# A change to a kernel

A Trainium2 kernel in Tile. Each change is traced through the code before it is run; then its result is given, and at the end why.

## The inputs

From the reference program:

~~~python
D_MODEL = 1024
BATCH = 1
SEQ = 1024
DEPTH = 2
N_META = 16
CHUNK = 64
N_PAD = (-N_META) % CHUNK
DN_HEADS = 4
DN_HEAD_DIM = 128
DN_WIDTH = DN_HEADS * DN_HEAD_DIM
SC_GROUPS = 4
SC_WIDTH = D_MODEL - DN_WIDTH
MIX_WIDTH = DN_WIDTH + SC_WIDTH
DN_CONV = 3
SC_CONV = 3
D_FF = ((-(-8 * D_MODEL // 3) + 255) // 256) * 256
RMS_EPS = 1e-6
L2_EPS = 1e-6
IN_SIZES = (3 * DN_WIDTH, DN_WIDTH, 2 * DN_HEADS, 2 * DN_HEADS, SC_WIDTH, SC_WIDTH, SC_WIDTH)
IN_WIDTH = 4 * DN_WIDTH + 4 * DN_HEADS + 3 * SC_WIDTH
kernel_name = "hymba_gdn_shortconv_encoder"
_drawn_inputs = setup_inputs
def setup_inputs(seed: int = 0) -> dict:
    key = jax.random.key(seed)
    ks = jax.random.split(key, 16)
    f32 = jnp.float32
    x = jax.random.normal(ks[0], (BATCH, SEQ, D_MODEL), f32)
    meta_tokens = jax.random.normal(ks[1], (N_META, D_MODEL), f32)
    norm1_w = 1.0 + 0.01 * jax.random.normal(ks[2], (DEPTH, D_MODEL), f32)
    w_in = jax.random.normal(ks[3], (DEPTH, D_MODEL, IN_WIDTH), f32) * D_MODEL ** -0.5
    conv_qkv_w = jax.random.normal(ks[4], (DEPTH, DN_CONV, 3 * DN_WIDTH), f32) * DN_CONV ** -0.5
    a_log = jnp.log(jax.random.uniform(ks[5], (DEPTH, 2, DN_HEADS), f32, minval=1.0, maxval=16.0))
    dt = jnp.exp(jax.random.uniform(ks[6], (DEPTH, 2, DN_HEADS), f32,
                                    minval=math.log(1e-3), maxval=math.log(1e-1)))
    dt_bias = dt + jnp.log(-jnp.expm1(-dt))
    dn_norm_w = 1.0 + 0.01 * jax.random.normal(ks[7], (DEPTH, DN_HEAD_DIM), f32)
    sc_conv_w = jax.random.normal(ks[8], (DEPTH, SC_CONV, SC_WIDTH), f32) * SC_CONV ** -0.5
    w_out = jax.random.normal(ks[9], (DEPTH, MIX_WIDTH, D_MODEL), f32) * MIX_WIDTH ** -0.5
    norm2_w = 1.0 + 0.01 * jax.random.normal(ks[10], (DEPTH, D_MODEL), f32)
    w_gate_up = jax.random.normal(ks[11], (DEPTH, D_MODEL, 2 * D_FF), f32) * D_MODEL ** -0.5
    w_down = jax.random.normal(ks[12], (DEPTH, D_FF, D_MODEL), f32) * D_FF ** -0.5
    final_norm_w = 1.0 + 0.01 * jax.random.normal(ks[13], (D_MODEL,), f32)
    return {"x": x, "meta_tokens": meta_tokens, "norm1_w": norm1_w, "w_in": w_in,
            "conv_qkv_w": conv_qkv_w, "a_log": a_log, "dt_bias": dt_bias,
            "dn_norm_w": dn_norm_w, "sc_conv_w": sc_conv_w, "w_out": w_out,
            "norm2_w": norm2_w, "w_gate_up": w_gate_up, "w_down": w_down,
            "final_norm_w": final_norm_w}
def setup_inputs(seed=0):
    import zlib
    import numpy as np
    out = dict(_drawn_inputs(seed))
    spreads = {}
    factors = {'meta_tokens': 2.865,
     'norm1_w': 3.116,
     'dn_norm_w': 8.0,
     'norm2_w': 6.153,
     'final_norm_w': 5.486}
    for name, (base, spread) in spreads.items():
        noise = np.random.default_rng([zlib.crc32(name.encode()), seed]).standard_normal(out[name].shape)
        drawn = base * np.exp(spread * noise) if base else spread * noise
        out[name] = __import__('jax').numpy.asarray(drawn.astype(out[name].dtype))
    for name, factor in factors.items():
        out[name] = (out[name] * factor).astype(out[name].dtype)
    return out
~~~

## The kernel

This version passes the check below. Parts that the changes do not touch are left out, as marked.

~~~python
from contextlib import ExitStack
import concourse.bass as bass
import concourse.tile as tile
from concourse import mybir
from concourse._compat import with_exitstack
F32 = mybir.dt.float32
F32R = mybir.dt.float32r
BF16 = mybir.dt.bfloat16
AF = mybir.ActivationFunctionType
ALU = mybir.AluOpType
DEPTH = 2
D = 1024
KT = 8
NMETA = 16
L = 1040
H = 4
HD = 128
FT = 22
# ... lines 19 to 32 left out
def trunk(ctx: ExitStack, tc: tile.TileContext, xT, w_in, w_ba, w_out, w_gu, w_dn,
          par_d, alog_d, dtb_d, cst_d, eye_d, out):
    nc = tc.nc
    sb = ctx.enter_context(tc.tile_pool(name="sb", bufs=1))
# ... lines 37 to 45 left out
    def row(tag, dt=F32, bufs=1):
        return sb.tile([128, L], dt, tag=tag, bufs=bufs, name=nm(tag))
    def t2k(tag):
        return sb.tile([128, 4, 128], F32, tag="ck2", bufs=5, name=nm(tag))
# ... lines 50 to 68 left out
    mm = nc.tensor.matmul
    act = nc.scalar.activation
    tt = nc.vector.tensor_tensor
    stt = nc.vector.scalar_tensor_tensor
    ts = nc.vector.tensor_scalar
    ptt = nc.gpsimd.tensor_tensor
    dma = nc.sync.dma_start
    adma = nc.scalar.dma_start
    qdma = nc.gpsimd.dma_start
    par = sb.tile([128, P_W], F32, name="par")
    dma(par, par_d)
    ones = sb.tile([128, 128], F32, name="ones")
    nc.vector.memset(ones, 1.0)
    epsc = sb.tile([128, 1], F32, name="epsc")
    act(out=epsc, in_=ones[:, 0:1], func=AF.Copy, scale=EPS)
# ... lines 84 to 118 left out
    def dense(ws, xs, chunks, evac, pool=None, order=None):
        K = len(xs)
        banks = {}
        def part(c, ks):
# ... lines 123 to 130 left out
            for k in ks:
                (wh, wl), (xh, xl) = ws[k], xs[k]
                seen[0] += 1
                mm(ps[:, :n], wh, xh[:, n0:n1], start=(seen[0] == 1), stop=False)
                mm(ps[:, :n], wh, xl[:, n0:n1], start=False, stop=False)
                last_mm[0] = mm(ps[:, :n], wl, xh[:, n0:n1], start=False, stop=(seen[0] == K))
# ... lines 137 to 164 left out
    def split_scaled(h, wcol, xh, xl):
        act(out=xh, in_=h, func=AF.Copy, scale=wcol)
        return stt(out=xl, in0=h, scalar=wcol, in1=xh.bitcast(F32), op0=ALU.mult, op1=ALU.subtract)
    def add_sq(h, ss, first, add=nc.vector.tensor_tensor, dve=False, prev=None):
        if first:
# ... lines 170 to 177 left out
    cols = {}
    def finish_rstd(ss, chunks):
        for j, (n0, n1) in enumerate(chunks):
            n = n1 - n0
            ps = bank("abb"[j])
            mm(ps[:, :n], ones, ss[:, n0:n1], start=True, stop=True)
            act(out=ss[:, n0:n1], in_=ps[:, :n], func=AF.Sqrt, scale=1.0 / D, bias=cols["eps"])
            nc.vector.reciprocal(out=ss[:, n0:n1], in_=ss[:, n0:n1])
    def finish_bc(ss, n0, n1, dst, ps=None, r=None):
        e = (n1 - n0) // 4
        sums = ps is None
        ps = bank("a") if sums else ps
        for j in range(4 if sums else 0):
            mm(ps[32 * j:32 * j + 32, 0:e], ones[:, 0:32], ss[:, n0 + e * j:n0 + e * j + e], start=True, stop=True, skip_group_check=True)
        r = (c4k("r") if r is None else r)[:, 0:e]
        act(out=r, in_=ps[:, 0:e], func=AF.Sqrt, scale=1.0 / D, bias=cols["eps"])
        nc.vector.reciprocal(out=r, in_=r)
# ... lines 195 to 199 left out
    S = [(("a0", "a1", "a2"), "a3"), (("b0", "b1", "b2"), "b3")]
    def new_x(tags):
        (t0, t1, t2), r = tags
        A, B, C = big(t0, F32R), big(t1, F32R), big(t2, F32R)
# ... lines 204 to 212 left out
    for _ in range(11):
        mm(pw[:, 0:128], ones, ones, start=True, stop=True)
# ... lines 215 to 218 left out
    for j, (n0, n1) in enumerate(FULL):
# ... lines 220 to 228 left out
        if j == 0:
            hi, lo = (p1t[:, r, 0:1024].rearrange("p (k m) -> p k m", k=8) for r in (1, 2))
            for k0 in (0, 4):
                wsplit(w_in[0, 5, :, k0:k0 + 4, :], hi[:, k0:k0 + 4, :], lo[:, k0:k0 + 4, :], t2k("rw"))
# ... lines 233 to 236 left out
    def first_sums():
        for i in range(4):
# ... lines 239 to 245 left out
            for j in range(4):
                mm(fps[32 * j:32 * j + 32, 0:260], ones[:, 0:32], sqs[i][:, 260 * j:260 * j + 260], start=(i == 0), stop=(i == 3), skip_group_check=True)
        finish_bc(ss, 0, L, dram.tile([4, 260], F32, name=nm("rsd")), fps)
# ... lines 249 to 259 left out
    tt(out=sel2, in0=ident[:, 0:16], in1=ident[:, 32:48], op=ALU.add)
    for j in (2, 3):
        tt(out=sel2, in0=sel2, in1=ident[:, 32 * j:32 * j + 16], op=ALU.add)
    dma(misc, cst_d[:, C_MISC:C_MISC + 1])
    mask16 = misc[:, 0:1]
    cols["eps"] = epsc
# ... lines 266 to 269 left out
    hsrc = xT
    for l in range(DEPTH):
# ... lines 272 to 294 left out
        def conv(src, dst, wc, prev=None, o=0):
            after(act(out=dst[:, o:L], in_=src[:, o:L], func=AF.Copy, scale=pcol(wc + 1)), prev)
# ... lines 297 to 314 left out
        hrows = hv if l == 0 else hr
# ... lines 316 to 319 left out
        def gate_rows():
            for (n0, n1) in FULL:
                ps = pacc()
                for k in range(KT):
                    j = k % 4
                    mm(ps[32 * j:32 * j + 32, :n1 - n0], wb[:, k, :], hrows[k][:, n0:n1], start=(k < 4), stop=(k > 3), skip_group_check=True)
                act(out=bat[:, n0:n1], in_=ps[:, :n1 - n0], func=AF.Copy)
        def gates():
            tt(out=bat, in0=bat, in1=rstd, op=ALU.mult)
            ps = bank("b")
            for c in range(9):
                s0 = 0 if c == 0 else 16 + 128 * (c - 1)
                mm(ps[:, c * 16:(c + 1) * 16], bat[:, s0:s0 + 128], sel2, start=True, stop=True)
# ... lines 333 to 338 left out
            sv = [scr[:, 144 * i:144 * i + 144] for i in range(4)]
            psv = ps[:, 0:144].rearrange("p (c q e) -> p c q e", c=9, q=2)
            for d in range(2):
                tt(out=sv[0][:, 36 * d:36 * d + 36].rearrange("p (c h) -> p c h", c=9), in0=psv[:, :, 1, 4 * d:4 * d + 4],
                   in1=dtb[:, l, 4 * d:4 * d + 4].unsqueeze(1).to_broadcast([128, 9, 4]), op=ALU.add)
                ts(out=sv[0][:, 72 + 36 * d:108 + 36 * d].rearrange("p (c h) -> p c h", c=9), in0=psv[:, :, 0, 4 * d:4 * d + 4], scalar1=-1.0, scalar2=None, op0=ALU.mult)
            act(out=sv[1], in_=sv[0], func=AF.Abs)
            act(out=sv[1], in_=sv[1], func=AF.Exp, scale=-1.0)
            ts(out=sv[2], in0=sv[1], scalar1=2.0, scalar2=None, op0=ALU.add)
            nc.vector.reciprocal(out=sv[2], in_=sv[2])
            tt(out=sv[1], in0=sv[1], in1=sv[2], op=ALU.mult)
            tt(out=sv[2], in0=sv[1], in1=sv[1], op=ALU.mult)
            ts(out=sv[3], in0=sv[2], scalar1=1.0 / 17.0, scalar2=None, op0=ALU.mult)
            for q in (15, 13, 11, 9, 7, 5, 3):
                stt(out=sv[3], in0=sv[3], scalar=1.0 / q, in1=sv[2], op0=ALU.add, op1=ALU.mult)
            stt(out=sv[3], in0=sv[3], scalar=1.0, in1=sv[1], op0=ALU.add, op1=ALU.mult)
            ts(out=sv[0], in0=sv[0], scalar1=0.0, scalar2=None, op0=ALU.max)
            stt(out=sv[0], in0=sv[3], scalar=2.0, in1=sv[0], op0=ALU.mult, op1=ALU.add)
# ... lines 357 to 359 left out
            for d in range(2):
                tt(out=g[:, d], in0=sv[0][:, 36 * d:36 * d + 36].rearrange("p (c h) -> p c h", c=9),
# ... lines 362 to 364 left out
            for d in range(2):
                mm(psG[:, 36 * d:36 * d + 36], (utri, ltri)[d], fl(g)[:, 36 * d:36 * d + 36], start=True, stop=True)
            mm(psG[:, 72:144], ones, fl(g), start=True, stop=True)
# ... lines 368 to 374 left out
            tt(out=fl(nGb), in0=fl(negG), in1=sv[0][:, 72:144], op=ALU.subtract)
# ... lines 376 to 386 left out
        def normalise(dst, l2, r):
            r4 = row(Y[1] + "f")[:, 0:260]
            act(out=r4, in_=l2[:, 0:260], func=AF.Sqrt, scale=1.0, bias=epsc)
            nc.vector.reciprocal(out=r4, in_=r4)
            for h in range(H):
                qdma(rnd[r + h].rearrange("(a c) -> a c", a=4), r4.rearrange("(a b) c -> a b c", b=32)[:, h, :])
            for h in range(H):
                bc = c4k("bc")
                qdma(bc, rnd[r + h].partition_broadcast(128))
                tt(out=dst[:, h, :], in0=dst[:, h, :], in1=bc, op=ALU.mult)
        def k_out(c, prev):
# ... lines 398 to 403 left out
            kt = t2k("kt")
            act(out=kt[0:n].rearrange("p a b -> p (a b)"), in_=ps[0:n], func=AF.Copy)
            adma(vkd[c, 0:n, 1, :], kt[0:n].rearrange("p a b -> p (a b)"))
# ... lines 407 to 427 left out
        def chunk_g(c):
# ... lines 429 to 437 left out
            adma(gr[0:n, 0:nd, :, 0:n], gd[c, 0:nd, :, 0:n].partition_broadcast(n))
# ... lines 439 to 441 left out
            act(out=gr[0:n, 0:nd, :, 0:n], in_=gr[0:n, 0:nd, :, 0:n], func=AF.Exp, scale=-1.0)
            if c > 0:
                adma(dtd[c].rearrange("d p x -> p d x"), gr.rearrange("p d h i -> p d (h i)"))
            elif not last:
                for d in ds:
                    adma(dtd[c, d].rearrange("p (h i) -> p h i", h=4)[0:n, :, 0:n], gr[0:n, d, :, 0:n])
        def chunk_p(c):
            n, s0 = span(c)
            kk = bank("b").rearrange("p (h i) -> p h i", h=4)
            for h in range(H):
                end = mm(kk[:, h, 0:n], KTt[:, h, s0:s0 + 128], KTt[:, h, s0:s0 + n], start=True, stop=True)
                if h == 0:
                    after(end, last_mm[0])
            k_out(c, end)
            for d in (dirs0 if c == 0 else (0, 1)):
                gr = ptm[c % 4][:, d]
                P0 = t2k("p0")[0:16, :, 0:16] if c == 0 else None
                dst = P0 if c == 0 else Pv[d][:, 4 * c - 4:4 * c, :]
                tt(out=dst, in0=kk[0:n, :, 0:n], in1=gr[0:n, :, 0:n], op=ALU.mult)
                if c == 0:
                    dma(m0d[d, 0].rearrange("h j i -> j h i"), P0)
                    def meta(d=d):
                        mt = t2k("mt").rearrange("p a b -> p (a b)")[0:4].rearrange("p (w a b) -> p w a b", w=2, a=16)
                        Wm, Zm = mt[:, 0], mt[:, 1]
                        Tm = t2k("mt").rearrange("p a b -> p (a b)")[0:4, 0:256].rearrange("p (a b) -> p a b", a=16)
                        dma(Wm, m0d[d, 0])
                        dma(Zm, eye_d[0:4, :, :][:, 0:16, 0:16])
                        for s in (range(15, 0, -1) if d == 0 else range(0, 15)):
                            r0, r1, a0, a1 = (0, s, s, 16) if d == 0 else (s + 1, 16, 0, s + 1)
                            sh = [4, r1 - r0, a1 - a0]
                            ptt(out=Tm[:, r0:r1, a0:a1], in0=Wm[:, r0:r1, s:s + 1].to_broadcast(sh), in1=Zm[:, s:s + 1, a0:a1].to_broadcast(sh), op=ALU.mult)
                            ptt(out=Zm[:, r0:r1, a0:a1], in0=Zm[:, r0:r1, a0:a1], in1=Tm[:, r0:r1, a0:a1], op=ALU.subtract)
# ... lines 474 to 478 left out
        def chunk_a0():
            qk = bank("b")
            low(lambda: [mm(qk[32 * h:32 * h + 32, 0:16], KTt[:, h, 0:32], QT[:, h, 0:16], start=True, stop=True, skip_group_check=True) for h in range(H)])
            for d in range(2):
                dt_ = t2k("dt")[:, 0, 0:16]
# ... lines 484 to 486 left out
        def chunk_a(c):
# ... lines 488 to 491 left out
            low(lambda: [mm(qk[0:n, h, 0:n], KTt[:, h, s0:s0 + n], QT[:, h, s0:s0 + n], start=True, stop=True) for h in range(H)])
            for d in (0, 1):
                dt_ = t2k("dt")
                qdma(dt_[0:n, :, 0:n], dtd[c, d].rearrange("p (h i) -> p h i", h=4)[0:n, :, 0:n])
# ... lines 496 to 522 left out
        def invert():
# ... lines 524 to 526 left out
            def turn_back(d):
                rows, cols = (Xi[:, d], Xi[:, d].rearrange("p i c -> p c i"))[::1 - 2 * d]
                after(nc.vector.transpose(out=XB[d].rearrange("p q c -> p c q"), in_=cols), evacs[-1])
# ... lines 530 to 544 left out
            kw = dict(start=True, stop=True, skip_group_check=True)
# ... lines 546 to 548 left out
            def first(part):
# ... lines 550 to 552 left out
                def turn(q):
                    out = []
                    for i in range(2):
                        out += [mm(pss[i][B[s ^ 2 * i], q, :], Pv[d][B[f], 16 * i + q, B[s]], XB[d][B[f], 16 * i + q, :], **kw) for (d, f, s) in pairs]
                    return out
                low(lambda: [turn(q) for q in range(8 * part, 8 * part + 8)][0][0], True)
                if part == 1:
                    act(out=QS[:, halves[0], :], in_=pss[0], func=AF.Copy, scale=-1.0)
                    act(out=QS[H64[0], halves[1], :], in_=pss[1][H64[1]], func=AF.Copy, scale=-1.0)
                    act(out=QS[H64[1], halves[1], :], in_=pss[1][H64[0]], func=AF.Copy, scale=-1.0)
            def second_third(qs, part):
# ... lines 564 to 566 left out
                def turn(q):
                    out = [mm(ps2[B[f], q - qs.start, :], QS[B[s], q, :], Pv[d][B[s], q, B[s]], **kw) for (d, f, s) in pairs]
                    return out + [mm(ps3[B[s], q - qs.start, :], Pv[d][B[s], q, B[s]], QS[B[s], q, :], **kw) for (d, f, s) in (pairs[0], pairs[2])]
# ... lines 570 to 581 left out
            def fourth():
                pss = [view(bank("fb"[i % 2]), 64) for i in range(4)]
                def turns(i):
                    out = []
                    for q in range(8):
                        for j in (i, i + 1):
                            for d in range(2):
                                F_, S_ = H64[d], H64[1 - d]
                                out.append(mm(pss[j][S_ if j == i else F_, q, :], Pv[d][F_, 8 * j + q, S_], XF[F_, 8 * j + q, :], **kw))
                    return out
                low(lambda: [turns(i) for i in (0, 2)][0][0], True)
                for j in range(4):
                    if j % 2 == 0:
                        act(out=XS[:, eights[j], :], in_=pss[j], func=AF.Copy, scale=-1.0)
                    else:
                        act(out=XS[H64[0], eights[j], :], in_=pss[j][H64[1]], func=AF.Copy, scale=-1.0)
                        ts(out=XS[H64[1], eights[j], :], in0=pss[j][H64[0]], scalar1=-1.0, scalar2=None, op0=ALU.mult)
            def fifth():
                pss = [view(bank("fb"[i % 2]), 64) for i in range(4)]
                def turns(i):
                    out = []
                    for q in range(8):
                        for j in (i, i + 1):
                            for d in range(2):
                                F_, S_ = H64[d], H64[1 - d]
                                out.append(mm(pss[j][F_ if j == i else S_, q, :], XS[S_, 8 * j + q, :], Pv[d][S_, 8 * j + q, S_], **kw))
# ... lines 608 to 617 left out
            return ([lambda: turn_back(0), lambda: (turn_back(1), fill()), None] + [lambda i=i: first(i) for i in range(2)] + [None] + [lambda qs=qs, i=i: second_third(qs, i) for qs in halves for i in range(2)]
                    + [None, fourth, None, fifth])
        l2s = {}
        def sums(which, q, sq_):
            if which not in l2s:
                l2s[which] = bank("f")
            for j, (n0, n1) in enumerate([(260 * j, 260 * j + 260) for j in range(4)]):
                one = mm(l2s[which][32 * j:32 * j + 32, :n1 - n0], sel[:, 3 - q:35 - q], sq_[:, n0:n1], start=(q == 0), stop=(q == 3), skip_group_check=True)
# ... lines 626 to 631 left out
        def query_lengths(l2):
            r4 = t2k("r4").rearrange("p a b -> p (a b)")[:, 0:260]
            nc.vector.tensor_copy(r4, l2[:, 0:260])
            for h in range(H):
                qdma(rnd[h].rearrange("(a c) -> a c", a=4), r4.rearrange("(a b) c -> a b c", b=32)[:, h, :])
            rows = t2k("rows").rearrange("p a b -> p (a b)")[:, 0:128]
            nc.gpsimd.memset(rows, 0.0)
            for h in range(H):
                qdma(rows[9 * h:9 * h + 1, 0:16], rnd[h:h + 1, 0:16])
                qdma(rows[9 * h + 1:9 * h + 9, :], rnd[h, 16:L].rearrange("(c p) -> c p", p=128))
# ... lines 642 to 714 left out
        def v_store(i, v, c0):
            ps = pa()
            if c0 == 0:
                low(lambda: nc.tensor.transpose(ps[:, 0:128], v[:, 0:128], ident))
                vm = t2k("vm")[0:32, 0, :]
# ... lines 720 to 725 left out
            else:
# ... lines 727 to 730 left out
                adma(vkd[c0:c0 + 4, :, 0, i * 128:(i + 1) * 128].rearrange("c p e -> p c e"), vt.rearrange("p (c e) -> p c e", c=4))
# ... lines 732 to 739 left out
        def sc_tile(i):
            t0 = trow()
            inproj(16 + 3 * i, to_row(t0), chunks=near)
            tt(out=t0[:, o1:L], in0=t0[:, o1:L], in1=rstd[:, o1:L], op=ALU.mult)
# ... lines 744 to 747 left out
            inproj(17 + 3 * i, times(t0), chunks=near)
            t2 = trow()
            conv(t0, t2, P_SC + 3 * i, o=o1)
# ... lines 751 to 776 left out
        St = [t2k("S") for _ in range(2)]
        qso = [t2k("qs") for _ in range(2)]
# ... lines 779 to 787 left out
        def scan_step(d, c, first, final, tied=False, behind=None):
# ... lines 789 to 801 left out
            def gm(*args, **kw):
                one = mm(*args, **kw)
# ... lines 804 to 812 left out
            if first:
# ... lines 814 to 823 left out
            if not first:
# ... lines 825 to 827 left out
                for h in range(H):
                    act(out=qs[0:n, h, :], in_=b1[0:n, h, :], func=AF.Copy, scale=negE[0:n, d, c, h:h + 1])
# ... lines 830 to 834 left out
            for h in range(H):
                if not final:
                    ready[d]["C"] = act(out=vs[0:n, h, :], in_=vr[0:n, h, :], func=AF.Copy, scale=bkd[0:n, d, c, h:h + 1])
# ... lines 838 to 845 left out
            for h in range(H):
                gm(po[0:n, h, :], As[h], vn[0:n, h, :], start=True, stop=True, skip_group_check=True)
            if not final:
                for h in range(H):
                    if first:
# ... lines 851 to 854 left out
            if c not in done:
                done.add(c)
                if first:
# ... lines 858 to 863 left out
        def meta_step(d, tied=False, behind=None):
# ... lines 865 to 873 left out
            def heads(ps, lhs, rhs, ph=None, start=True, stop=True):
                for h in range(H):
                    one = mm(ps[P[h], 0:128], lhs(h), rhs(h), start=start, stop=stop, skip_group_check=True)
# ... lines 877 to 881 left out
            if d == 0:
# ... lines 883 to 887 left out
                for h in range(H):
                    ready[d]["C"] = act(out=bd[P[h], 128 * h:128 * h + 128], in_=b1[P[h], 0:128], func=AF.Copy, scale=m0[P[h], 0:1])
# ... lines 890 to 892 left out
                one = mm(b0, K, bd, start=True, stop=True)
# ... lines 894 to 901 left out
            act(out=qs, in_=b1[:, 0:128], func=AF.Copy, scale=m0[:, 1:2])
# ... lines 903 to 906 left out
            heads(b1, lambda h: at0[1][J[h], :], lambda h: vn[J[h], :], "C", True, False)
            heads(b1, lambda h: at0[0][J[h], :], lambda h: ex[J[h], :], None, False, True)
            sz = rec[:, base + 1536:base + 2048].rearrange("p (h e) -> p h e", h=4)[:, :, 0:16]
            dma(sz, szd[:, :, 0:16].rearrange("m p t -> p m t"))
            o = fin[:, 512 * (nfin[0] % 2):512 * (nfin[0] % 2) + 128]
            nfin[0] += 1
            tt(out=o, in0=b1[:, 0:128], in1=qs, op=ALU.subtract)
            pt = pa()
            st = sb.tile([128, 4], F32, tag="st", bufs=2, name=nm("st"))[:, 0:1]
            act(out=pt[:, 0:128], in_=o, func=AF.Square, accum_out=st)
            stt(out=st, in0=st, scalar=1.0 / HD, in1=m0[:, 2:3], op0=ALU.mult, op1=ALU.add)
            act(out=st, in_=st, func=AF.Sqrt)
            nc.vector.reciprocal(out=st, in_=st)
            ts(out=o, in0=o, scalar1=st, scalar2=None, op0=ALU.mult)
            nc.tensor.transpose(pt[:, 0:128], o, ident)
            tt(out=O[:, :, 0:16], in0=pt[:, 0:128].rearrange("p (h t) -> p h t", h=4)[:, :, 0:16], in1=sz, op=ALU.mult)
        def finalize(c, n, s0, pof, qs, sz):
            ob = fin[:, 512 * (nfin[0] % 2):512 * (nfin[0] % 2) + 512]
            nfin[0] += 1
            o = ob[0:n].rearrange("p (h e) -> p h e", h=4)
            dma(sz, szd[:, :, s0:s0 + n].rearrange("m p t -> p m t"))
            dma(ob[0:n], od[c])
            tt(out=o, in0=o, in1=qs[0:n], op=ALU.subtract)
            tt(out=ob[0:n], in0=pof, in1=ob[0:n], op=ALU.add)
            pt = v4(pa())
            st = sb.tile([128, 4], F32, tag="st", bufs=2, name=nm("st"))
            for h in range(H):
                act(out=pt[0:n, h, :], in_=o[:, h, :], func=AF.Square, accum_out=st[0:n, h:h + 1])
            stt(out=st[0:n], in0=st[0:n], scalar=1.0 / HD, in1=g[0:n, 0, c, :], op0=ALU.mult, op1=ALU.add)
            act(out=st[0:n], in_=st[0:n], func=AF.Sqrt)
            nc.vector.reciprocal(out=st[0:n], in_=st[0:n])
            tt(out=o, in0=o, in1=st[0:n].unsqueeze(2).to_broadcast([n, 4, 128]), op=ALU.mult)
            for h in range(H):
                nc.tensor.transpose(pt[:, h, 0:n], o[:, h, :], ident[0:n, 0:n])
            tt(out=O[:, :, s0:s0 + n], in0=pt[:, :, 0:n], in1=sz, op=ALU.mult)
        nb = 8 if last else 9
        order = [((1, s), (0, s)) if s < nb else ((0, s),) for s in range(9)]
        for group in order:
            steps = []
            for i, (d, s) in enumerate(group):
                c, tied, behind = s if d == 0 else 8 - s, len(group) > 1 and 1 + i, ends_[-3] if s == 8 else None
                steps.append(meta_step(d, tied, behind) if c == 0 else scan_step(d, c, s == 0, s == (8, nb - 1)[d], tied, behind))
            prios = [base - 17000 + 400 * s + 200 * i for i, (d, s) in enumerate(group)]
            while steps:
                for i, one in enumerate(list(steps)):
                    at_prio(prios[i])
                    try:
                        next(one)
                    except StopIteration:
                        steps[i] = None
                    prios[i] = tc.cur_priority
                if None in steps:
                    steps = []
        at_prio(top + 300000)
        mmp[0] = base + 2000000
        chunks = ochunks
        hb = [big(X[0][0]), big(X[0][1])]
        hr = [hb[m // 4][:, m % 4, :] for m in range(KT)]
        t0 = o0
        yh = big(X[0][2], F32R)
        ys, yt = [], []
        for i in range(4):
            t = trow() if i < 2 else (hb[1][:, i, :] if last else big("P1")[:, 0, :]) if i < 3 else y3
            if i < 3:
                dma(t[:, t0:L], yd[i][:, t0:L])
            yt.append(t)
            ys.append((yh[:, i, :], row(X[1], F32R, 3) if i < 3 else row(X[1] + "f", F32R)))
        for j, (n0, n1) in enumerate(chunks):
            for t, (hi, lo) in zip(yt, ys):
                after(act(out=hi[:, n0:n1], in_=t[:, n0:n1], func=AF.Copy), read.get((1, 2)) if j and not last else None)
                tt(out=lo[:, n0:n1], in0=t[:, n0:n1], in1=hi[:, n0:n1].bitcast(F32), op=ALU.subtract)
        def add_h(m, then=None):
            def f(ps, n0, n1):
                tt(out=hr[m][:, n0:n1], in0=ps, in1=hr[m][:, n0:n1], op=ALU.add)
                if then is not None:
                    then(n0, n1)
            return f
        def next_norm(m, xm, wcol, ss):
            def f(n0, n1):
                split_scaled(hr[m][:, n0:n1], wcol, xm[0][:, n0:n1], xm[1][:, n0:n1])
# ... lines 987 to 993 stand in the diff
        E = (L - o0) // 4
        NB = 2 * E
        cut = [o0 + E * i for i in range(5)]
        hcut = [[(cut[1], cut[2]), (cut[2], cut[3])], [(cut[0], cut[1]), (cut[3], cut[4])]]
        for (n0, n1) in hcut[0] + hcut[1]:
            for h in range(H):
                act(out=oh[:, h, n0:n1], in_=O[:, h, n0:n1], func=AF.Copy)
                tt(out=ol[:, h, n0:n1], in0=O[:, h, n0:n1], in1=oh[:, h, n0:n1].bitcast(F32), op=ALU.subtract)
        os_ = [(oh[:, h, :], ol[:, h, :]) for h in range(H)]
        def half(ap, z):
            v = ap.rearrange("p (g e) -> p g e", g=4) if len(ap.shape) == 2 else ap.rearrange("p k (g e) -> p k g e", g=4)
            s = slice(1, 3) if z == 0 else slice(0, 4, 3)
            return v[:, s, :] if len(ap.shape) == 2 else v[:, :, s, :]
        at_prio(base + 3000000)
        evp[0], wpr[0] = base + 2100000, base + 2200000
        ss = row("rstd")
        def out_part(z, m):
            dense(wload(w_out[l, m, :, 0:4, :], 4), os_, hcut[z], add_h(m), pwide)
            v, sv = half(hr[m][:, o0:L], z), half(ss[:, o0:L], z)
            if m == 0:
                act(out=sv, in_=v, func=AF.Square)
            else:
                sq = c4k("sq")[:, 0:NB].rearrange("p (g e) -> p g e", g=2)
                act(out=sq, in_=v, func=AF.Square)
                tt(out=sv, in0=sv, in1=sq, op=ALU.add)
            for (n0, n1) in hcut[z]:
                dma(hd[m][:, n0:n1], hr[m][:, n0:n1])
        def t_tile(tag):
            t = big(tag, F32R).rearrange("p a (b e) -> p (a b) e", b=2)
            return t[:, 0:4, 0:NB], t[:, 4:8, 0:NB]
        def t_split(T, src, z, k0):
            hi, lo = (t[:, k0:k0 + 2, :].rearrange("p k (g e) -> p k g e", g=2) for t in T)
            s = half(src[:, k0:k0 + 2, o0:L], z)
            act(out=hi, in_=s, func=AF.Copy)
            tt(out=lo, in0=s, in1=hi.bitcast(F32), op=ALU.subtract)
        def hx(k, z):
            return half(hr[k][:, o0:L], z)
        def t_split_w(T, k, z):
            hi, lo = (t[:, k % 4, :].rearrange("p (g e) -> p g e", g=2) for t in T)
            split_scaled(hx(k, z), pcol(P_N2 + k), hi, lo)
        def t_sum(k, z, src, col, other, op=ALU.subtract):
            stt(out=hx(k, z), in0=src, scalar=col, in1=other, op0=ALU.mult, op1=op)
        ad = dram.tile([FT, 128, L], F32, name=nm("ad"))
        ring = [None]
        wn = [0]
        def wslot(early=False):
            i = 0 if early else wn[0] % 7
            wn[0] += not early
            if i in (0, 2, 4):
                return tuple(wp.tile([128, WK, 128], F32R, tag=t, name=nm(t)) for t in ("whi", "wlo"))
            if ring[0] is None:
                ring[0] = big(X[0][1], F32R).rearrange("p a b -> p (a b)")[:, 0:4096].rearrange("p (s k m) -> p s k m", s=8, k=4)
            j = {1: 0, 3: 2, 5: 4, 6: 6}[i]
            return ring[0][:, j], ring[0][:, j + 1]
        def w_op(src, early=False):
            hi, lo = wslot(early)
            n = src.shape[1]
            hi, lo = hi[:, 0:n, :], lo[:, 0:n, :]
            hasten(wpr, lambda: act(out=hi, in_=src, func=AF.Copy))
            hasten(wpr, lambda: tt(out=lo, in0=src, in1=hi.bitcast(F32), op=ALU.subtract))
            return hi, lo
        bn = [0]
        def pbank():
            bn[0] += 1
            return bank(("acc", "f", "acc", "b", "acc", "f", "b", "a")[bn[0] % 8])
        CW = E if E * 4 > 1024 else NB
        NJ = NB // CW
        def prod(ps, w, t, j, first, stop=True, prev=None):
            nk = w[0].shape[1]
            for k in range(nk):
                cs = slice(CW * j, CW * j + CW)
                th, tl = (t[0][k], t[1][k]) if isinstance(t[0], list) else (t[0][:, k, :], t[1][:, k, :])
                one = mm(ps[:, :CW], w[0][:, k, :], th[:, cs], start=first and k == 0, stop=False, skip_group_check=True)
                if prev is not None and k == 0:
                    after(one, prev)
                mm(ps[:, :CW], w[0][:, k, :], tl[:, cs], start=False, stop=False, skip_group_check=True)
                one = mm(ps[:, :CW], w[1][:, k, :], th[:, cs], start=False, stop=stop and k == nk - 1, skip_group_check=True)
            return one
        def raw4(tag):
            if tag == "raw":
                return wp.tile([128, WK, 128], F32, tag="raw", bufs=2, name=nm("raw"))
            return t2k("rw")
# ... lines 1076 to 1111 left out
        for m in range(KT + 2):
# ... lines 1113 to 1125 left out
            if k < 4:
                if k == 0:
                    T["T1"] = t_tile(Y[0][2])
                act(out=hx(k, 1), in_=hx(k, 1), func=AF.Copy, scale=pcol(P_N2 + k))
# ... lines 1130 to 1153 left out
        finish_bc(ss, o0, L, rsd[0], r=early[2][1][:, o0:L])
# ... lines 1155 to 1161 left out
        at, read_out = [0], {}
# ... lines 1163 to 1339 left out
        for f in range(FT):
# ... lines 1341 to 1373 left out
            end = f == FT - 1
            for n, a in ([("S3", A21), ("A22", A22), ("S4", s4), ("A12", A12)] if end else
# ... lines 1376 to 1393 left out
            def p3(j):
                prod(ps["c", j], W["S4"], T["B22"], j, False)
                (gadd if end else gset)(ps["c", j], j)
            def p6(j):
# ... lines 1398 to 1401 left out
                (gset if end else gadd)(ps["b", j], j)
            def block():
                P = [pbank(), ps["c", 1] if NJ == 2 else pbank(), ps["c", 0]]
                A, (B, C, D) = kw, bw
                def bp(b, w, k, t, first=False):
                    wh, wl = (v[:, k:k + 2, :] for v in w)
                    for i in range(2):
                        mm(P[b][:, :E], wh[:, i, :], t[0][:, i, :], start=first and i == 0, stop=False, skip_group_check=True)
                        mm(P[b][:, :E], wh[:, i, :], t[1][:, i, :], start=False, stop=False, skip_group_check=True)
                        mm(P[b][:, :E], wl[:, i, :], t[0][:, i, :], start=False, stop=i == 1, skip_group_check=True)
# ... lines 1412 to 1437 left out
                bp(1, D, 0, TB[3])
# ... lines 1439 to 1456 left out
            if end:
# ... lines 1458 to 1483 left out
                block_operands(False)
                block_operands(True)
        hb = [big(X[0][0]), big(X[0][1])]
        hr = [hb[m // 4][:, m % 4, :] for m in range(KT)]
        dw["B"] = flat(Y[0][1])
        ax = big(X[0][2], F32R)
        rest = []
        def plain_load(f):
            dw["u", f] = b_room(2)
            dma(dw["u", f], ad[f][:, o0:L])
            held["u", f], held["v", f] = (NB * ((nr[1] - i) % 7) for i in (1, 2))
        def plain_row(f):
            u = dw.pop(("u", f))
            del held["u", f], held["v", f]
            lo = row(X[1], F32R, 3) if f < 3 else row(X[1] + "f", F32R)
            act(out=ax[:, f, o0:L], in_=u, func=AF.Copy)
            behind(tt(out=lo[:, o0:L], in0=u, in1=ax[:, f, o0:L].bitcast(F32), op=ALU.subtract))
            rest.append((ax[:, f, :], lo))
        wds = []
        fin_w = []
        def last_weights(m):
            if not fin_w:
                fin_w.append(flat(Y[0][2], F32R)[:, 0:4096].rearrange("p (m k e) -> p m k e", m=8, k=4))
                rows = [row(Y[1], F32R, 3) for _ in range(3)] + [row(Y[1] + "f", F32R)]
                fin_w.append([r[:, 512 * q:512 * q + 512].rearrange("p (k e) -> p k e", k=4) for r in rows for q in range(2)])
            hi, lo = fin_w[0][:, m], fin_w[1][m]
            wsplit(w_dn[l, m, :, 0:NF, :], hi, lo, raw4(("raw", "ck2")[m % 2]))
            wds.append([(hi[:, k], lo[:, k]) for k in range(4)])
        TO = {"P2": (0, 0, ALU.add), "P1": (0, 0, ALU.add), "P5": (1, 1, ALU.add), "P3": (0, 1, ALU.add),
              "P6": (0, 1, ALU.add), "P7": (1, 1, ALU.add), "P4": (1, 0, ALU.add)}
        FIRST = {"P2": (0, 0), "P5": (1, 1), "P3": (0, 1), "P7": (1, 0)}
        bks, begun = {}, {}
        for i in range(NF):
            u = (42, 44, 46, 70)[i]
            under[u - 3].append(lambda i=i: plain_load(i))
            under[u].append(lambda i=i: plain_row(i))
        for u, (p, b, m) in enumerate(UNITS):
            if b == 1 and p in FIRST:
                dh, z = FIRST[p]
                q = 4 * dh + m
                after(dma(half(hr[q][:, o0:L], z), half(hd[q][:, o0:L], z)), begun[u - 2])
            at[0] = u
            for fn in under[u]:
                fn()
            if last and u == 77:
                for q in range(KT):
                    last_weights(q)
            if not last and u >= len(UNITS) - 2:
                pre["dn", u - len(UNITS) + 2] = wload(w_dn[l, u - len(UNITS) + 2, :, 0:NF, :], NF)
            if p in ("P5", "P2", "P1") and b == 0:
                for j in range(NJ):
                    bks[p == "P2", m, j] = pbank()
            wh, wl = dw.pop(("w", u))
            for j in range(NJ):
                ps = bks[p == "P2", m, j]
                cs = slice(CW * j, CW * j + CW)
                for k in range(3):
                    th, tl = t_slot(3 * (u // 4) + k)
                    st = p in ("P2", "P5", "P1") and b == 0 and k == 0
                    en = b == NBK - 1 and k == 2
                    one = mm(ps[:, :CW], wh[:, k, :], th[:, cs], start=st, stop=False, skip_group_check=True)
                    begun.setdefault(u, one)
                    mm(ps[:, :CW], wh[:, k, :], tl[:, cs], start=False, stop=False, skip_group_check=True)
                    mm(ps[:, :CW], wl[:, k, :], th[:, cs], start=False, stop=en, skip_group_check=True)
                if b == NBK - 1:
                    dh, z, op = TO[p]
                    h = part(hr[4 * dh + m], z, j)
                    read_out[u] = tt(out=h, in0=pin(ps), in1=h, op=op)
        if not last:
            x = new_x(Y)
        ss = row("rstd")
        if not last:
            for m in range(KT):
                then = next_norm(m, x[m], par[:, (l + 1) * P_L + P_N1 + m:(l + 1) * P_L + P_N1 + m + 1], ss)
                dense(pre.pop(("dn", m)) if m < 2 else wload(w_dn[l, m, :, 0:NF, :], NF), rest, chunks, add_h(m, then), pwide)
                dma(hd[m], hr[m])
        else:
            def last_scale(n0, n1, ps, e):
                r = c4k("r")[:, 0:e]
                act(out=r, in_=ps[:, 0:e], func=AF.Sqrt, scale=1.0 / D, bias=cols["eps"])
# ... lines 1564 to 1570 stand in the diff
                h = hr[q][:, n0:n1]
# ... lines 1572 to 1581 stand in the diff
                ps = bank("a")
                def summed(v, first, end):
                    for j in range(4):
                        mm(ps[32 * j:32 * j + 32, 0:e], ones[:, 0:32], v[:, e * j:e * j + e], start=first, stop=end, skip_group_check=True)
                for m in range(KT):
                    h = hr[m][:, n0:n1]
                    dense(wds[m], rest, [(n0, n1)], add_h(m), pwide)
                    if m < KT - 1:
                        add_sq(h, sv, m == 0)
                    else:
                        summed(sv, True, False)
                        sq = c4k("sq")[:, 0:n1 - n0]
                        act(out=sq, in_=h, func=AF.Square)
                        summed(sq, False, True)
                    act(out=h, in_=h, func=AF.Copy, scale=par[:, 2 * P_L + m:2 * P_L + m + 1])
                    if pend:
                        pend.pop(0)()
                pb = last_scale(n0, n1, ps, e)
                if n1 < L:
                    pend = [lambda q=q, n0=n0, n1=n1, mul=tt if n0 == 16 and q > 5 else ptt: scaled(q, n0, n1, mul, ss[:, n0:n1], dma) for q in range(KT)]
            for q in range(KT):
                mul, by = (ptt, sv) if q in (3, 6) else (tt, pb)
                scaled(q, n0, n1, mul, by, (dma, adma)[q % 2])
        if not last:
            finish_bc(ss, 0, L, rsd[1])
        hsrc = hd
_NAMES = ["xT", "w_in", "w_ba", "w_out", "w_gu", "w_dn", "par", "alog", "dtb", "cst", "eye"]
def layout(**inp):
    import numpy as np
    f = lambda n: np.asarray(inp[n], dtype=None)
    a = {}
    h = np.concatenate([f("meta_tokens"), f("x")[0]], axis=0)
    a["xT"] = np.ascontiguousarray(h.T).reshape(8, 128, L)
    def tiles(w, kt):
        d, k, m = w.shape
        return np.ascontiguousarray(w.reshape(d, kt, 128, m // 128, 128).transpose(0, 3, 2, 1, 4))
    wi = f("w_in")
    order = [wi[:, :, 0:2048]]
    for i in range(4):
        for base in (2576, 3088, 2064):
            order.append(wi[:, :, base + 128 * i:base + 128 * i + 128])
    a["w_in"] = tiles(np.concatenate(order, axis=2), 8)
    a["w_ba"] = np.ascontiguousarray(wi[:, :, 2048:2064].reshape(DEPTH, 8, 128, 16).transpose(0, 2, 1, 3))
    a["w_out"] = tiles(f("w_out"), 8)
    gu = tiles(f("w_gate_up"), 8)
    a["w_gu"] = np.ascontiguousarray(gu.reshape(DEPTH, 2, FT, 128, 8, 128).transpose(0, 2, 1, 3, 4, 5))
    a["w_dn"] = tiles(f("w_down"), FT)
    par = np.zeros((128, P_W), np.float32)
    for l in range(DEPTH):
        o = l * P_L
        par[:, o + P_N1:o + P_N1 + 8] = f("norm1_w")[l].reshape(8, 128).T
        par[:, o + P_N2:o + P_N2 + 8] = f("norm2_w")[l].reshape(8, 128).T
        par[:, o + P_CV:o + P_CV + 36] = f("conv_qkv_w")[l].reshape(3, 12, 128).transpose(2, 1, 0).reshape(128, 36)
        par[:, o + P_SC:o + P_SC + 12] = f("sc_conv_w")[l].reshape(3, 4, 128).transpose(2, 1, 0).reshape(128, 12)
        par[:, o + P_DN] = f("dn_norm_w")[l]
    par[:, 2 * P_L:2 * P_L + 8] = f("final_norm_w").reshape(8, 128).T
    a["par"] = par
    a["alog"] = np.ascontiguousarray(f("a_log").reshape(DEPTH, 8))
    a["dtb"] = np.ascontiguousarray(f("dt_bias").reshape(DEPTH, 8))
    cst = np.zeros((128, C_W), np.float32)
    i = np.arange(128)
    cst[:, C_ID:C_ID + 128] = np.eye(128)
    cst[:, C_UT:C_UT + 128] = i[:, None] <= i[None, :]
    cst[:, C_LT:C_LT + 128] = i[:, None] >= i[None, :]
    cst[:, C_NF:C_NF + 128] = np.where(i[:, None] > i[None, :], BIG, 0.0)
    cst[:, C_NB:C_NB + 128] = np.where(i[:, None] < i[None, :], BIG, 0.0)
    cst[:, C_SEL:C_SEL + 16] = np.eye(4).reshape(1, 16)
    cst[0:16, C_SEL2:C_SEL2 + 16] = np.eye(16)
    cst[16:32, C_SEL2:C_SEL2 + 16] = np.eye(16)
    cst[0:16, C_MISC] = 1.0
    a["cst"] = cst
    a["eye"] = np.ascontiguousarray(np.broadcast_to(np.eye(32, dtype=np.float32), (128, 32, 32)))
    return a
def kernel(**inputs):
    import numpy as np
    import concourse.bacc as bacc
    from concourse.bass_utils import run_bass_kernel_spmd
    nc = bacc.Bacc("TRN2", target_bir_lowering=False, num_devices=1)
    arrays, args = {}, []
    lay = layout(**inputs)
    for name in _NAMES:
        arrays[f"in_{name}"] = lay[name]
        args.append(nc.dram_tensor(f"in_{name}", lay[name].shape, mybir.dt.from_np(lay[name].dtype), kind="ExternalInput").ap())
    args.append(nc.dram_tensor("out_0", (8, 128, 1024), F32, kind="ExternalOutput").ap())
    with tile.TileContext(nc, schedule_with_timeline_sim=True) as tc:
        trunk(tc, *args)
    r = run_bass_kernel_spmd(nc, [arrays], core_ids=[0])
    o = np.asarray(r.results[0]["out_0"]).reshape(1024, 1024)
    return np.ascontiguousarray(o.T).reshape(1, 1024, 1024)
~~~

## The check

Each version is built for the chip and then run in the instruction-level simulator with its race detector on. The run must end, and the outputs must be finite and agree with the reference within bounds. A version can fail by a data race, a semaphore race, a deadlock, NaN or inf, wrong values, a read of memory that it has not written, or a refusal by the build. The simulator fills memory that was never written with NaN and refuses most reads of bytes that still belong to an earlier tile. Tile gives a tile its slot at its first write; tiles of one tag take their slots in the order in which the code first writes them, while other ready work may be reordered; a deadlock over slots is found when the kernel is built. The race detector takes semaphore waits and drains, with what follows from them, as order. Queue order serves between TensorE's matmuls and transposes, except in the row-tile case below; on another engine it does not order a compute instruction's write after an earlier compute instruction's read, whatever the distance. It also counts as data races, when nothing orders them, two engines on one PSUM bank and 32-partition quadrant, reads included; two matmuls from different row tiles of one tiling mode into one bank and quadrant; and two Pool instructions in which different Q7 cores both read or both write the same 16 partitions, the cores being counted from each operand's start partition. A wait on an engine's compute instruction covers its earlier compute instructions. Most reads of SBUF or PSUM bytes last written under another tensor's name are refused, padding included.

## Change 1, to the kernel above

~~~diff
--- before.py
+++ after.py
@@ -987,7 +987,7 @@
                 add_sq(hr[m][:, n0:n1], ss[:, n0:n1], m == 0)
             return f
         for m in range(KT):
-            dma(hr[m][:, t0:L], hsrc[m][:, t0:L])
+            (qdma if m < 2 and l == 0 else dma)(hr[m][:, t0:L], hsrc[m][:, t0:L])
             dense(wload(w_out[l, m, :, 4:8, :], 4), ys, chunks, add_h(m))
         mmp[0] = None
         oh, ol = (sb.tile([128, 4, L], F32R, tag=f"P{d}", name=nm("o")) for d in range(2))
@@ -1564,7 +1564,7 @@
                 nc.vector.reciprocal(out=r, in_=r)
                 pb = bank("b")
                 for j in range(4):
-                    mm(pb[:, e * j:e * j + e], pick[:, j, :], r, start=True, stop=True)
+                    mm(pb[:, e * j:e * j + e], pick[32 * j:32 * j + 32, :], r[32 * j:32 * j + 32], start=True, stop=True, skip_group_check=True)
                 act(out=ss[:, n0:n1], in_=pb[:, 0:n1 - n0], func=AF.Copy)
                 return pb[:, 0:n1 - n0]
             def scaled(q, n0, n1, mul, by, store):
@@ -1572,10 +1572,10 @@
                 mul(out=h, in0=h, in1=by, op=ALU.mult)
                 store(out[q, :, n0 - 16:n1 - 16], h)
             pend = []
-            pick = t2k("pick")
+            pick = t2k("pick")[:, 0, :]
             nc.gpsimd.memset(pick, 0.0)
             for j in range(4):
-                nc.gpsimd.memset(pick[32 * j:32 * j + 1, j, :], 1.0)
+                nc.gpsimd.memset(pick[32 * j:32 * j + 1, :], 1.0)
             for (n0, n1) in FIN:
                 e = (n1 - n0) // 4
                 sv = ss[:, n0:n1]
~~~

### Trace

1. The diff, hunk by hunk.
 - Hunk 1: in `for m in range(KT)`, the load `hr[m][:, t0:L]` from `hsrc[m]` moves from the SP queue to the Pool queue (`qdma`) for m = 0, 1 of layer 0.
 - Hunk 2: in `last_scale`, four broadcast matmuls into `pb = bank("b")` change from K = 128 with `pick[:, j, :]` to K = 32 with `pick[32 * j:32 * j + 32, :]` and `r[32 * j:32 * j + 32]`, and gain `skip_group_check=True`.
 - Hunk 3: `pick` becomes `t2k("pick")[:, 0, :]`, shape [128, 128], tag ck2; the four 1.0 memsets write row 32j of it.

2. Hunk 1, layer 0. The source is `hsrc = xT`, an input, so no earlier DRAM write has to land first. The destination `hr[m]` lies in `big(X[0][0])`, the same tile as before; Tile generates the semaphores for the Pool-queue DMA as for the SP one. Source and destination are both fp32, so no cast is involved, and a plain copy is allowed on either path. The consumer `add_h(m)` reads `hr[m]` with `in1=hr[m][:, n0:n1]`, a tracked dependency. For m = 2 to 7, and in layer 1, `dma` remains. This closes.

3. Hunk 3. Is every byte of `pick` that gets read also written? `nc.gpsimd.memset(pick, 0.0)` covers [128, 128]; then rows 0, 32, 64 and 96 get 1.0. Hunk 2 reads rows 32j to 32j+31, columns 0 to 127, all inside that view. The unwritten remainder of the t2k tile is never read through `pick`. The slot comes from the same `t2k` call as before, at the same place, so ck2 slot order is unchanged. The overwrites follow a full memset on Pool under one tile name; row 32j belongs to core 2j in both, and Tile tracks the overlap.

4. Values of hunk 2. `summed` writes `ps[32 * j:32 * j + 32, 0:e]` with ones[:, 0:32], so rows 32j to 32j+31 of `r` hold the sums of segment j after Sqrt and reciprocal, on all 128 partitions. For j = 0, the product over K = 32 has weight 1 only at row 0, giving r[0, :] on all 128 output partitions. For j = 3, row 96 supplies segment 3. The numbers equal those of the old K = 128 form. Both operands start at 32j, so the row position matches.

5. Which PE tiles do those matmuls occupy? K = 32 at start partitions 0, 32, 64, 96 selects row groups 0, 1, 2, 3; the output has M = 128 columns, so each writes partitions 0–127, that is all four quadrants. The outputs are `pb[:, e * j:e * j + e]`, disjoint columns of one bank: `act` reads `pb[:, 0:n1 - n0]` as one tile of at most 512 fp32.

6. Is anything placed between j = 0 and j = 1? The loop body is the single `mm`; each waits on `pick` and `r`, and both are ready before j = 0. No engine reads `pb` until the `act` after the loop. So j = 0 to 3 issue back to back, with only TensorE queue order among them. The Trainium skill's PSUM page says different row tiles may not access one bank at the same time, that software must synchronise them, and that two such writes of one tiling mode into one bank × quadrant raise a collision. Its TensorE page says matmuls from distinct row groups run concurrently, starts about 4 ns apart. Queue order therefore does not serve, and Tile gives two TensorE instructions only queue order.

7. Could disjoint columns save it? The rule goes by bank and quadrant; the skill records collisions or silently wrong sums regardless of column count. The old form had K = 128, one row tile, so the question did not arise there. Contrast `fourth`: rows F_ and rows S_ of one bank are sent to opposite halves (`S_ if j == i else F_`), so two row tiles never meet in a quadrant. The new loop has no such separation.

8. `skip_group_check=True` only concerns the accumulation-group check; each matmul has start and stop, so clearing bits by the next one loses no data. It adds no order.

9. Weighing. Hunks 1 and 3 close. Hunk 2 runs in the last layer for every FIN range, on every schedule, with four different row tiles writing quadrants 0–3 of one bank without a wait. The forecast is a reported data race on PSUM in `last_scale`; values and build otherwise look sound.

Verdict before the run: it fails with a data race (chance of passing: 5 in 100).

### Result

The version failed with a data race.

~~~text
PsumBankConflict: PSUM bank conflict (core 0): PE WRITE(pb_2583_24572) and the earlier PE WRITE(pb_2583_24572) both use PSUM bank 2, partitions 0-31, and nothing orders them: the earlier instruction is PE instruction #15446 and engine PE is only synchronized with PE instructions through #15430. PSUM collision: two Tensor Engine matmuls from different row tiles (stationary operands at SBUF partitions 0 and 32, tiling mode 32x128) write the same PSUM bank quadrant (partitions 0-127 and 0-127) without ordering. The PE array runs different row tiles of one tiling mode concurrently; on trn2 this is NRT error 1004 (PSUM_COLLISION) at 4 or more fp32 columns per matmul and silently wrong sums at 1-2 columns.
Prior Instruction I-24573 :  PE Matmult wait:S[Pool_49]>=98 out=[dt.float32@pb_2583_24572_set:[[512, 128], [1, 128]]] in=[dt.float32@r_2582_24569_set:[[1040, 32], [1, 128]], dt.float32@pick_2565_24413_set:[[512, 32], [1, 128]]] start_tensor_calc=True stop_tensor_calc=True tile_size=(32, 128) tile_position=(0, 0)  update:S[PE_49]++1
Current Instruction I-24574 :  PE Matmult wait:S[Pool_49]>=99 out=[dt.float32@pb_2583_24572_set+128:[[512, 128], [1, 128]]] in=[dt.float32@r_2582_24569_set+33280:[[1040, 32], [1, 128]], dt.float32@pick_2565_24413_set+16384:[[512, 32], [1, 128]]] start_tensor_calc=True stop_tensor_calc=True tile_size=(32, 128) tile_position=(32, 0)  update:S[PE_49]++1
~~~

## Trying a fix

Step 6 of the trace found it: `I-24573` and `I-24574` are j = 0 and j = 1 in `last_scale`, row tiles (0, 0) and (32, 0), both writing bank 2 through `pb`, with PE synchronized only through #15430, short of #15446.

~~~diff
--- before.py
+++ after.py
@@ -1566,5 +1566,5 @@
                 for j in range(4):
                     mm(pb[:, e * j:e * j + e], pick[32 * j:32 * j + 32, :], r[32 * j:32 * j + 32], start=True, stop=True, skip_group_check=True)
-                act(out=ss[:, n0:n1], in_=pb[:, 0:n1 - n0], func=AF.Copy)
+                    act(out=ss[:, n0 + e * j:n0 + e * j + e], in_=pb[:, e * j:e * j + e], func=AF.Copy)
                 return pb[:, 0:n1 - n0]
             def scaled(q, n0, n1, mul, by, store):
~~~

Each ScalarE copy waits for its own matmul. Tile serializes two engines on one bank of a tensor even at disjoint columns, so matmul j + 1 waits for copy j and thereby for matmul j. The four copies fill the same columns of `ss`, and no tile is added. The remaining risk is that Tile tracks the columns rather than the bank, or a fault in the tail that the first one hid; both look small. Chance of passing: 90 in 100.

The patched version passed the check.

The run confirms that a ScalarE copy inside the loop orders the four writes to one bank (the patched version was not run on a chip). It cures the fault: each matmul now follows the copy that waited for the one before, where queue order alone stood. The row tiles keep K = 32 and the compact `pick`; their overlap and the single copy of `pb` are given up. The Pool-queue load was not tested alone.

## Why change 1 failed

Two matmuls from different row tiles of one tiling mode may not write one PSUM bank and quadrant without order between them. The check states that queue order does not serve there, and the Trainium skill's PSUM page leaves the synchronisation to software. Before the change, K = 128 put all four matmuls in one row tile. A chip would be harmed: the message gives error 1004 at 4 or more fp32 columns.

The trace in hindsight. The forecast was right; steps 5 to 7 decided it.

Step 3 is false in "row 32j belongs to core 2j in both": cores are counted from the operand's start partition, so core 0 writes the row in the one-row memset. For j = 1 to 3 that differs from core 2j of the full memset. The patched version keeps these writes and passed.

Step 6 has no guarantee for "both are ready before j = 0": j = 0 waits for Pool_49>=98, j = 1 for >=99, one more Pool increment. That wait orders nothing between the two matmuls.

The patched version keeps the Pool-queue load of step 2, and the simulator accepted it there.

To carry over. When a matmul's contraction is cut to slices that fall in different row tiles of one tiling mode, check whether two such row tiles write the same PSUM bank and quadrant with no wait that orders them. Disjoint columns and TensorE queue order do not protect them.
